# A change to a kernel

A Trainium2 kernel in Tile. Each change is traced through the code before it is run; then its result is given, and at the end why.

## The inputs

From the reference program:

~~~python
D_MODEL = 1024
BATCH = 1
SEQ = 2048
DEPTH = 1
N_Q_HEADS = 8
N_KV_HEADS = 2
HEAD_DIM = 64
ATTN_WIDTH = N_Q_HEADS * HEAD_DIM
KV_WIDTH = N_KV_HEADS * HEAD_DIM
Q_BLOCK = 128
ROPE_THETA = 10000.0
ROPE_AXIS_DIM = HEAD_DIM // 2
GRID_W = 64
SSM_WIDTH = D_MODEL // 2
SSM_GROUP = 16
SSM_GROUPS = SSM_WIDTH // SSM_GROUP
SSM_STATE = 64
N_DIRS = 2
DT_MIN = 1e-3
DT_MAX = 1e-1
LAMBDA_RE_MAX = -1e-4
MIX_WIDTH = ATTN_WIDTH + SSM_WIDTH
IN_WIDTH = ATTN_WIDTH + 2 * KV_WIDTH + SSM_WIDTH
FFN_HIDDEN = -(-8 * D_MODEL // (3 * 256)) * 256
N_MOD = 6
NORM_EPS = 1e-6
kernel_name = "hymba_style_gqa_s5_bidir_encoder"
_first_inputs = setup_inputs
_narrow_inputs = setup_inputs
~~~

The reference program's inputs, by name, type and shape:

~~~text
x: float32 [1, 2048, 1024]
c: float32 [1, 1024]
w_ada: float32 [1, 1024, 6144]
b_ada: float32 [1, 6144]
norm1: float32 [1, 1024]
w_in: float32 [1, 1024, 1280]
q_norm: float32 [1, 64]
k_norm: float32 [1, 64]
ssm_lam_re: float32 [1, 2, 32, 64]
ssm_lam_im: float32 [1, 2, 32, 64]
ssm_log_dt: float32 [1, 2, 32]
ssm_b_re: float32 [1, 2, 32, 64, 16]
ssm_b_im: float32 [1, 2, 32, 64, 16]
ssm_c_re: float32 [1, 2, 32, 16, 64]
ssm_c_im: float32 [1, 2, 32, 16, 64]
ssm_d: float32 [1, 512]
w_glu: float32 [1, 512, 512]
b_glu: float32 [1, 512]
attn_out_norm: float32 [1, 512]
ssm_out_norm: float32 [1, 512]
w_out: float32 [1, 1024, 1024]
norm2: float32 [1, 1024]
w_ffn_in: float32 [1, 1024, 5632]
w_ffn_out: float32 [1, 2816, 1024]
final_norm: float32 [1024]
~~~

## The kernel

This version passes the check below. Parts that the changes do not touch are left out, as marked.

~~~python
import numpy as np
from contextlib import ExitStack
import concourse.bass as bass
import concourse.tile as tile
from concourse import mybir
from concourse._compat import with_exitstack
F32 = mybir.dt.float32
F32R = mybir.dt.float32r
AF = mybir.ActivationFunctionType
ALU = mybir.AluOpType
AX = mybir.AxisListType
PSUM = bass.MemoryType.PSUM
DRAM = bass.MemoryType.DRAM
P = 128
D = 1024
KD = D // P
S = 16
HD = 64
NQ = 8
NKV = 2
G = 32
C = 16
ST = 64
E8 = 8
M = 256
GC = 4
NGC = G // GC
EB = 7
RATE = 4
AHEAD = 2
FH = 2816
KF = FH // P
EPS = 1e-6
TWO_PI = 2.0 * np.pi
# ... lines 35 to 37 left out
MAGIC = 12582912.0
E_F32 = float(np.float32(np.e))
E_CORR = float(1.0 - np.log(np.float64(np.float32(np.e))))
GELU_A = 0.044715
GELU_S = float(np.sqrt(2.0 / np.pi))
@with_exitstack
def tile_encoder(ctx: ExitStack, tc: tile.TileContext, I, O, stop=None, dbg=None):
    nc = tc.nc
    V = nc.vector
    A = nc.scalar
    GP = nc.gpsimd
    T = nc.tensor
    dma = nc.sync.dma_start
    dma_a = nc.scalar.dma_start
    cp = ctx.enter_context(tc.tile_pool(name="const", bufs=1))
    dp = ctx.enter_context(tc.tile_pool(name="scratch", bufs=1, space=DRAM))
    def const(shape, name, dt=F32):
        return cp.tile(shape, dt, tag=name, name=name)
    def dram(shape, name):
        return dp.tile(shape, F32, tag=name, name=name)
    ident = const([P, P], "ident")
# ... lines 59 to 62 left out
    V.memset(mhalf, -0.5)
    q_d = dram([P, S, 512], "q_d")
    k_d = dram([P, S, NKV, 2, HD], "k_d")
    u_d = dram([P, S, 512], "u_d")
    o_d = dram([P, S, 512], "o_d")
    x2_d = dram([P, S, D], "x2_d")
    bt_d = dram([NGC, P, GC * 2 * P], "bt_d")
    ck_d = dram([NGC, P, GC * 2 * P], "ck_d")
    g_d = dram([2, D], "g_d")
    ext_d = dram([G, C, 15 * C], "ext_d")
    xv = I["x"][0].rearrange("(n s) d -> n s d", s=S)
    ov = O[0].rearrange("(n s) d -> n s d", s=S) if O is not None else None
    def rstd(pool, ss, n, width, tag):
        t = pool.tile([P, n], F32, tag=tag + "a", name=tag + "a")
        GP.tensor_scalar(t, ss, 1.0 / width, EPS, op0=ALU.mult, op1=ALU.add)
        r = pool.tile([P, n], F32, tag=tag + "b", name=tag + "b")
        GP.tensor_tensor(r, t, mhalf[:, :n], op=ALU.pow)
        return r
    cols = const([P, 72], "cols")
    modc = const([P, 48], "modc")
    gain2 = const([P, KD], "gain2")
    r8 = const([P, G], "r8")
    pkv = ctx.enter_context(ExitStack())
    kv_p = pkv.enter_context(tc.tile_pool(name="kv", bufs=1))
    v_sb = kv_p.tile([P, S, NKV, HD], F32, tag="v_sb", name="v_sb")
    un = kv_p.tile([P, 2, 11, G], F32, tag="un", name="un")
    rb = kv_p.tile([P, 2, G, 8], F32, tag="rb", name="rb")
    def tt(o, a, b, op, eng=V):
        eng.tensor_tensor(o, a, b, op=op)
    MUL, ADD, SUB = ALU.mult, ALU.add, ALU.subtract
    def cmul(ore, oim, are, aim, bre, bim, t0, t1, eng=V):
        tt(t0, are, bre, MUL, eng)
        tt(t1, aim, bim, MUL, eng)
        tt(ore, t0, t1, SUB, eng)
        tt(t0, are, bim, MUL, eng)
        tt(t1, aim, bre, MUL, eng)
        tt(oim, t0, t1, ADD, eng)
    def rot_levels(rot, rt, lvs, gs, n, eng):
        for lv in lvs:
            L = 1 << lv
            x0 = un[:, 0, 3 + lv, gs].unsqueeze(2).to_broadcast([P, n, L])
            x1 = un[:, 1, 3 + lv, gs].unsqueeze(2).to_broadcast([P, n, L])
            cmul(rot[:, 0, :, L:2 * L], rot[:, 1, :, L:2 * L], rot[:, 0, :, 0:L], rot[:, 1, :, 0:L],
                 x0, x1, rt[0][:, :, 0:L], rt[1][:, :, 0:L], eng)
    with ExitStack() as p1:
        ps_tr = p1.enter_context(tc.tile_pool(name="ps_tr", bufs=2, space=PSUM))
        ps_bg = p1.enter_context(tc.tile_pool(name="ps_bg", bufs=2, space=PSUM))
        ps_mm = p1.enter_context(tc.tile_pool(name="ps_mm", bufs=1, space=PSUM))
        wp = p1.enter_context(tc.tile_pool(name="w_in", bufs=1))
        s1 = p1.enter_context(tc.tile_pool(name="s1", bufs=1))
        ap = p1.enter_context(tc.tile_pool(name="ada", bufs=4))
        sq = p1.enter_context(tc.tile_pool(name="ssm_set", bufs=1))
        tpa = p1.enter_context(tc.tile_pool(name="t1", bufs=2))
        def trp(name="bg"):
            return ps_bg.tile([P, 512], F32, tag="bg", name=name)
        gain1b = s1.tile([P, D], F32, tag="gain1b", name="gain1b")
        sh1b = s1.tile([P, D], F32, tag="sh1b", name="sh1b")
        pa = ExitStack()
        sp = pa.enter_context(tc.tile_pool(name="ssm_tmp", bufs=1))
        cc = sq.tile([P, 3, G, C], F32, tag="cc", name="cc")
        cre, cim, ncim = cc[:, 0], cc[:, 1], cc[:, 2]
        bb_ = sq.tile([P, 2, G, C], F32, tag="bb_", name="bb_")
        pcd = sq.tile([P, 2, G, E8], F32, tag="pcd", name="pcd")
        pbd = sq.tile([P, 2, G, E8], F32, tag="pbd", name="pbd")
        dcol = sq.tile([P, 8], F32, tag="dcol", name="dcol")
        dmask = sq.tile([P, C], F32, tag="dmask", name="dmask")
        ut0 = sq.tile([P, G], F32, tag="ut0", name="ut0")
        ut1 = sq.tile([P, G], F32, tag="ut1", name="ut1")
        def un_sq(i):
            a0, a1 = un[:, 0, i, :], un[:, 1, i, :]
            tt(ut0, a0, a0, MUL)
            tt(ut1, a1, a1, MUL)
            tt(un[:, 0, i + 1, :], ut0, ut1, SUB)
            V.scalar_tensor_tensor(un[:, 1, i + 1, :], a0, 2.0, a1, op0=MUL, op1=MUL)
        def un_norm(i):
            tt(ut0, un[:, 0, i, :], un[:, 0, i, :], MUL)
            tt(ut1, un[:, 1, i, :], un[:, 1, i, :], MUL)
            tt(ut0, ut0, ut1, ADD)
            V.tensor_scalar(ut0, ut0, -0.5, 1.5, op0=MUL, op1=ADD)
            for r in range(2):
                tt(un[:, r, i, :], un[:, r, i, :], ut0, MUL)
        def expand(ch, eng=V):
            gs = slice(GC * ch, GC * ch + GC)
            BS = [P, GC, E8, C]
            def w4(name):
                return sq.tile(BS, F32, tag=name, name=name)
            def e_(x):
                return x[:, gs].unsqueeze(3).to_broadcast(BS)
            def c_(x):
                return x[:, gs].unsqueeze(2).to_broadcast(BS)
            u0, u1, bre, bim = w4("u0"), w4("u1"), w4("bre"), w4("bim")
            ck = sq.tile([P, GC, 2, E8, C], F32, tag="ck", name="ck")
# ... lines 155 to 165 left out
            bt = sq.tile([P, GC, 2, P], F32, tag="bt", name="bt")
# ... lines 167 to 175 left out
            bbp = sq.tile([P, 2, GC, 64], F32, tag="bbp", name="bbp")
# ... lines 177 to 191 left out
            esb = sq.tile([P, 144], F32, tag="esb", name="esb")
# ... lines 193 to 198 left out
        with pa:
            cn = s1.tile([KD, P], F32, tag="cn", name="cn", bufs=1)
            dma(cn, I["c"].rearrange("b (k p) -> (b k) p", p=P))
            nr = s1.tile([72, P], F32, tag="nr", name="nr", bufs=1)
# ... lines 203 to 205 left out
            th = s1.tile([KD, P], F32, tag="cth", name="cth", bufs=1)
            A.activation(th, cn, AF.Tanh, scale=0.5)
            cs2 = s1.tile([KD, P], F32, tag="cs2", name="cs2", bufs=1)
# ... lines 209 to 212 left out
            cz = s1.tile([P, KD, 32], F32, tag="cz", name="cz", bufs=1)
# ... lines 214 to 217 left out
            def ada_chunk(c0, w):
                wa = ap.tile([P, KD, w], F32, tag="wa", name="wa")
                dma(wa, wada[:, :, c0:c0 + w])
                pa_ = trp("ps_ada")
                for k in range(KD):
                    q = k % 4
                    T.matmul(pa_[32 * q:32 * q + 32, 0:w], cz[:, k, :], wa[:, k, :],
                             start=k < 4, stop=k >= 4, tile_position=(0, 32 * q))
                mr = ap.tile([P, w], F32, tag="mr", name="mr", bufs=2)
                A.copy(mr, pa_[:, 0:w])
                vec, off = c0 // D, c0 % D
                gs = slice(off, off + w)
                gb = {0: sh1b, 1: gain1b, 2: g_d[0:1], 5: g_d[1:2]}.get(vec)
                pc = trp("ps_modc")
                if gb is None:
                    i0 = c0 // P
                    n = w // P
                    for i in range(n):
                        T.matmul(pc[:, i:i + 1], mr[:, P * i:P * (i + 1)], ones[:, 0:1], start=True, stop=True)
                    V.tensor_tensor(modc[:, i0:i0 + n], pc[:, 0:n], cols[:, 24 + i0:24 + i0 + n], op=ALU.add)
                else:
                    bb = ap.tile([P, w], F32, tag="bb", name="bb", bufs=2)
                    dma(bb, I["b_ada"][0:1, c0:c0 + w].to_broadcast([P, w]))
                    T.matmul(pc[:, 0:w], ones, mr, start=True, stop=True)
                    gv = gb[:, gs] if vec < 2 else bb
                    V.tensor_tensor(gv, pc[:, 0:w], bb, op=ALU.add)
                    if vec >= 2:
                        dma(gb[:, gs], bb[0:1])
                    if vec == 1:
                        nb = ap.tile([P, w], F32, tag="nb", name="nb", bufs=1)
                        dma(nb, I["norm1"][0:1, gs].to_broadcast([P, w]))
                        V.scalar_tensor_tensor(gb[:, gs], gb[:, gs], 1.0, nb, op0=ALU.add, op1=ALU.mult)
                if vec == 4 and off + w == D:
                    V.scalar_tensor_tensor(gain2, modc[:, 32:40], 1.0, cols[:, 8:16], op0=ALU.add, op1=ALU.mult)
            for j in list(range(8, 16)) + list(range(8)):
                ada_chunk(P * j, P)
            whi = wp.tile([P, KD, 1280], F32R, tag="whi", name="whi")
            wlo = wp.tile([P, KD, 1280], F32R, tag="wlo", name="wlo")
            for k in range(KD):
                wr = ap.tile([P, 1280], F32, tag="wa", name="w_in_raw")
# ... lines 258 to 260 left out
            gn = tpa.tile([P, 2, HD], F32, tag="gn", name="gn", bufs=1)
            for i, nm in enumerate(("q_norm", "k_norm")):
                dma(gn[:, i], I[nm].to_broadcast([P, HD]))
            def in_prep(s):
                xt = tpa.tile([P, D], F32, tag="xt", name="xt", bufs=2)
                dma(xt, xv[:, s, :])
                rc = tpa.tile([P, 2, HD], F32, tag="rc", name="rc", bufs=2)
                dma(rc[:, 0], I["rope_cos"][:, s, :])
                dma(rc[:, 1], I["rope_sin"][:, s, :])
                ta = tpa.tile([P, 2, 2, HD], F32, tag="ta", name="ta")
# ... lines 271 to 274 left out
                ht = tpa.tile([P, 2, KD, P], F32R, tag="ht", name="ht", bufs=2)
                ss = tpa.tile([P, 1], F32, tag="ss", name="ss", bufs=2)
# ... lines 277 to 280 left out
                for h in range(2):
                    pt = ps_tr.tile([P, 512], F32, tag="tr", name="ps_tr")
# ... lines 283 to 290 left out
            lam = sp.tile([G, 2, 2, ST], F32, tag="lam", name="lam")
            for i, nm in enumerate(("ssm_lam_re", "ssm_lam_im")):
                dma_a(lam[:, i], I[nm][0].rearrange("d g p -> g d p"))
            ldt = sp.tile([P, G], F32, tag="ldt", name="ldt")
            for d in range(2):
                dma_a(ldt[ST * d:ST * d + ST, :], I["ssm_log_dt"][0, d:d + 1, :].to_broadcast([ST, G]))
            braw = sq.tile([P, 2, G, C], F32, tag="bt", name="braw")
# ... lines 298 to 300 left out
            craw = sq.tile([P, 2, 4, 2, ST], F32, tag="ck", name="craw")
# ... lines 302 to 308 left out
            def st(name, n=G):
                return sp.tile([P, n], F32, tag=name, name=name)
# ... lines 311 to 365 left out
            tb0 = sq.tile([P, G, C], F32, tag="u0", name="tb0")
            tb1 = sq.tile([P, G, C], F32, tag="u1", name="tb1")
# ... lines 368 to 370 left out
            pw = sp.tile([P, 2, G, 9], F32, tag="pw", name="pw")
            tp0 = sp.tile([P, G, 4], F32, tag="tp0", name="tp0")
            tp1 = sp.tile([P, G, 4], F32, tag="tp1", name="tp1")
# ... lines 374 to 391 left out
            pb0 = sq.tile([P, 2, G, E8], F32, tag="bim", name="pb0")
            tq0 = sq.tile([P, G, E8], F32, tag="u0", name="tq0")
            tq1 = sq.tile([P, G, E8], F32, tag="bre", name="tq1")
# ... lines 395 to 399 left out
            ph = sp.tile([P, G], F32, tag="ph", name="ph")
# ... lines 401 to 404 left out
        def in_main(s, ht, ta):
            pz = []
            for i, (c0, c1) in enumerate(((0, 512), (512, 768), (768, 1280))):
                pp = ps_mm.tile([P, 512], F32, tag=f"mm{i}", name=f"ps_z{i}", bufs=2 if i == 0 else 1)
# ... lines 409 to 415 left out
            us = tb.tile([P, 512], F32, tag="us", name="us", bufs=1)
# ... lines 417 to 419 left out
            ssq = tpa.tile([P, 10], F32, tag="ssq", name="ssq")
            jk = tb.tile([P, HD], F32, tag="jk", name="jk")
# ... lines 422 to 425 left out
            for i, (src, n, off) in enumerate(((pq, NQ, 0), (pk, NKV, NQ))):
                w = n * HD
                a = tb.tile([P, 512], F32, tag="ra", name="ra", bufs=1)
                b = tb.tile([P, 512], F32, tag="rb", name="rbb", bufs=1)
# ... lines 430 to 437 left out
                if i == 0:
                    qo = tb.tile([P, NQ, HD], F32, tag="sqr", name="qo", bufs=1)
# ... lines 440 to 442 left out
                else:
                    ko = tb.tile([P, NKV, 2, HD], F32, tag="ko", name="ko", bufs=1)
                    for u in range(2):
                        tt(ko[:, :, u], a[:, 0:w].rearrange("q (h e) -> q h e", e=HD), rr.unsqueeze(2).to_broadcast([P, n, HD]), MUL)
                    dma(k_d[:, s], ko)
        def bg_ada():
            for j in range(16, 48):
                ada_chunk(P * j, P)
                yield
        def bg_expand():
            for ch in range(NGC):
                yield from expand(ch)
        def bg_rot():
            for i in range(3, 10):
                un_sq(i)
                if i % 2 == 0:
                    un_norm(i + 1)
                yield
            V.memset(rb[:, 0, :, 0], 1.0)
            V.memset(rb[:, 1, :, 0], 0.0)
            rt = [sq.tile([P, G, 4], F32, tag=f"rt{i}", name="rbt") for i in range(2)]
            for lv in range(3):
                rot_levels(rb, rt, (lv,), slice(0, G), G, V)
                yield
        tb = p1.enter_context(tc.tile_pool(name="tb", bufs=1))
        bgs = [(bg_ada(), 2), (bg_expand(), 3), (bg_rot(), 1)]
# ... lines 469 to 480 left out
    if stop == "1":
        for k, v in (("q_d", q_d), ("k_d", k_d), ("u_d", u_d), ("bt_d", bt_d), ("ck_d", ck_d), ("ext_d", ext_d), ("v_sb", v_sb), ("modc", modc[:, 24:40])):
            dma(dbg[k], v)
        return
    NB = 4
    p23 = ctx.enter_context(ExitStack())
    gp_ = p23.enter_context(tc.tile_pool(name="g2", bufs=1))
    g2t = gp_.tile([P, S, 512], F32, tag="g2t", name="g2t")
    MUL, ADD, SUB = ALU.mult, ALU.add, ALU.subtract
    with ExitStack() as p2:
        ps_m = p2.enter_context(tc.tile_pool(name="ps_m", bufs=1, space=PSUM))
        ps_1 = p2.enter_context(tc.tile_pool(name="ps_1", bufs=3, space=PSUM))
        ps_s = p2.enter_context(tc.tile_pool(name="ps_s", bufs=2, space=PSUM))
        ps_o = p2.enter_context(tc.tile_pool(name="ps_o", bufs=1, space=PSUM))
        kp = p2.enter_context(tc.tile_pool(name="kp", bufs=1))
        at = p2.enter_context(tc.tile_pool(name="at", bufs=2))
        sm = p2.enter_context(tc.tile_pool(name="sm", bufs=1))
        def misc(name, tag="am"):
            return ps_m.tile([P, 512], F32, tag=tag, name=name)
        lo, hi = slice(0, HD), slice(HD, P)
        ka = [kp.tile([P, S * P], F32R, tag=f"ka{i}", name=f"ka{i}") for i in range(NKV)]
        kb = [kp.tile([P, S * P], F32R, tag=f"kb{i}", name=f"kb{i}") for i in range(NKV)]
        for i in range(NKV):
            GP.memset(kb[i][hi].bitcast(F32), 1.0)
        mn = [kp.tile([P, 8, HD], F32, tag=f"mn{i}", name=f"mn{i}") for i in range(2)]
        for t in mn:
            GP.memset(t, 0.0)
        for g in range(8):
            kd = at.tile([P, 2, NKV, P], F32, tag="ot", name="kd")
            dma(kd, k_d[:, 2 * g:2 * g + 2].rearrange("n s h u e -> n s h (u e)"))
            pt = misc("ps_kt", "am" if g % 2 else "sm")
            for i in range(NKV):
                for j in range(2):
                    T.transpose(pt[:, P * (2 * i + j):P * (2 * i + j + 1)], kd[:, j, i], ident)
            for i in range(NKV):
                cs_ = slice(256 * g, 256 * g + 256)
                pi = pt[:, 256 * i:256 * i + 256]
                A.copy(ka[i][:, cs_], pi)
                V.tensor_sub(kb[i][lo, cs_], pi[lo], ka[i][lo, cs_])
        units = {}
        def prep_q(u):
            b, hp = divmod(u, 4)
            qt = at.tile([P, 4, P], F32, tag="qt", name="qt")
            dma(qt, q_d[:, 4 * b:4 * b + 4, P * hp:P * hp + P])
            yield
            pt = misc("ps_qt")
            for j in range(4):
                T.transpose(pt[:, P * j:P * (j + 1)], qt[:, j], ident)
            qa = [at.tile([P, 512], F32R, tag=f"qa{h}", name=f"qa{h}", bufs=3) for h in range(2)]
            qb = [at.tile([P, 512], F32R, tag=f"qb{h}", name=f"qb{h}", bufs=3) for h in range(2)]
            A.copy(qa[0][lo], pt[lo])
            V.tensor_sub(qa[0][hi], pt[lo], qa[0][lo])
            A.copy(qb[0][lo], pt[lo])
            yield
            A.copy(qa[1][hi], pt[hi])
            V.tensor_sub(qa[1][hi], pt[hi], qa[1][hi])
            A.copy(qa[1][lo], pt[hi])
            A.copy(qb[1][lo], pt[hi])
            units[u] = (qa, qb)
            yield
        def prep_max(u):
            kv = (u % 4) // 2
            qa, qb = units[u]
            mx = at.tile([P, 8, 4], F32, tag="mx", name="mx")
            for h in range(2):
                for j in range(4):
                    for f in range(4):
                        p1_ = ps_1.tile([P, 512], F32, tag="s1", name="ps_s1")
# ... lines 549 to 551 left out
            m8 = at.tile([P, 8], F32, tag="m8", name="m8")
# ... lines 553 to 561 left out
        def finish(u, po, acc):
            b, hp = divmod(u, 4)
            ot = at.tile([P, 512], F32, tag="ot", name="ot")
# ... lines 565 to 572 left out
            rc = at.tile([P, 8], F32, tag="rcp", name="rcp")
# ... lines 574 to 578 left out
            on = at.tile([P, 8, HD], F32, tag="ot", name="on")
# ... lines 580 to 582 left out
        def run(g, n):
            for _ in range(n):
                if next(g, g) is g:
                    return
        def unit(u, bg, fin):
# ... lines 588 to 590 left out
            po = ps_o.tile([P, 512], F32, tag="po", name="ps_o")
            acc = [[at.tile([P, 512], F32, tag=f"acc{h}{e}", name=f"acc{h}{e}", bufs=2) for e in range(2)] for h in range(2)]
            es = [[None] * S for _ in range(2)]
            def pv(k):
                for h in range(2):
                    e_ = es[h][k]
                    T.matmul(po[HD * h:HD * h + HD], v_sb[:, k, kv, :], e_, start=k == 0, stop=k == S - 1)
                    if k in (1, 3):
                        (V if k == 1 else GP).tensor_tensor(acc[h][k // 2], es[h][k - 1], e_, op=ADD)
                    elif k > 3:
                        w = 0 if k % 5 in (0, 2) else 1
                        (V if w == 0 else GP).tensor_tensor(acc[h][w], acc[h][w], e_, op=ADD)
            for k in range(S):
                ks = slice(P * k, P * (k + 1))
                for h in range(2):
                    st_ = ps_s.tile([P, 512], F32, tag="st", name="ps_st")
                    T.matmul(st_, ka[kv][:, ks], qa[h], start=True, stop=False)
                    T.matmul(st_, kb[kv][:, ks], qb[h], start=False, stop=True)
                    e_ = at.tile([P, 512], F32, tag="e", name="e_", bufs=EB)
# ... lines 610 to 618 left out
        def prep_all():
            for u in range(16):
                for g in (prep_q(u), prep_max(u)):
                    for _ in g:
                        yield u
            yield 16
        stream = prep_all()
        at_u = [0]
        def advance(u, n):
            while at_u[0] <= u or (n > 0 and at_u[0] <= min(u + 2, 15)):
                at_u[0] = next(stream)
                n -= 1
        rots = {}
        def rot_chunk(c):
            gs = slice(GC * c, GC * c + GC)
            rot = sm.tile([P, 2, GC, M], F32, tag="rotl", name="rotl", bufs=2)
            for r in range(2):
                A.copy(rot[:, r, :, 0:8], rb[:, r, gs, :])
            for lv in range(3, 8):
                rt = [sm.tile([P, GC, M // 2], F32, tag=t, name="rt") for t in ("yx", "y2")]
                rot_levels(rot, rt, (lv,), gs, GC, GP)
                yield
            rots[c] = rot
        def ssm_chunk(c):
            W = GC * C
            gs = slice(GC * c, GC * c + GC)
            uc = sm.tile([P, S, W], F32, tag="st1", name="uc")
            dma(uc, u_d[:, :, W * c:W * (c + 1)])
            bt = sm.tile([P, GC, 2, P], F32, tag="btl", name="btl")
            dma(bt, bt_d[c].rearrange("q (g r x) -> q g r x", g=GC, r=2))
            ck = sm.tile([P, GC, 2, P], F32, tag="ckl", name="ckl")
            dma(ck, ck_d[c].rearrange("q (g r x) -> q g r x", g=GC, r=2))
            tp = sm.tile([P, GC, P], F32, tag="tp", name="tp")
# ... lines 652 to 654 left out
            uv = sm.tile([P, GC, 2, E8, C], F32, tag="st0", name="uv")
            for h in range(2):
                A.copy(uv[:, :, h], uc[:, E8 * h:E8 * (h + 1)].rearrange("q s (g c) -> q g s c", c=C)[:, :, ::-1, :])
            ut = sm.tile([P, GC, 2, P], F32, tag="ut", name="ut")
# ... lines 659 to 665 left out
            xs = sm.tile([P, 2, GC, M], F32, tag="xs", name="xs")
# ... lines 667 to 673 left out
            t0 = sm.tile([P, GC, M], F32, tag="st0", name="st0")
            t1 = sm.tile([P, GC, M], F32, tag="st1", name="st1")
            ys = sm.tile([P, 2, GC, M], F32, tag="ys", name="ys")
# ... lines 677 to 685 left out
            r0 = sm.tile([P, GC, M], F32, tag="r0", name="r0")
# ... lines 687 to 690 left out
            N_ = GC * M
# ... lines 692 to 709 left out
            for h in range(GC // 2):
# ... lines 711 to 717 left out
                yx = sm.tile([P, 512], F32, tag="yx", name="yx")
                A.copy(yx, py)
                y2 = sm.tile([P, 512], F32, tag="y2", name="y2")
# ... lines 721 to 730 left out
        def bg_ssm():
            run(rot_chunk(0), 99)
            for c in range(NGC):
                rg = rot_chunk(c + 1) if c + 1 < NGC else iter(())
                for i, _ in enumerate(ssm_chunk(c)):
                    if i % 3 == 0:
                        run(rg, 1)
                    yield
                run(rg, 99)
# ... lines 740 to 751 left out
    with ExitStack() as p3:
        ps_t = p3.enter_context(tc.tile_pool(name="ps_t", bufs=3, space=PSUM))
        ps_z = p3.enter_context(tc.tile_pool(name="ps_z", bufs=1, space=PSUM))
        ps_y = p3.enter_context(tc.tile_pool(name="ps_y", bufs=4, space=PSUM))
        w3 = p3.enter_context(tc.tile_pool(name="w3", bufs=1))
        t3 = p3.enter_context(tc.tile_pool(name="t3", bufs=2))
        wg = [w3.tile([P, 4, 512], F32R, tag=f"wg{i}", name=f"wg{i}") for i in range(2)]
        wo = [w3.tile([P, KD, D], F32R, tag=f"wo{i}", name=f"wo{i}") for i in range(2)]
        g1b = w3.tile([P, D], F32, tag="g1b", name="g1b")
        dma(g1b, g_d[0:1].to_broadcast([P, D]))
        hb = w3.tile([P, 512], F32, tag="hb", name="hb")
        dma(hb, I["b_glu"].to_broadcast([P, 512]))
        V.tensor_scalar(hb, hb, 0.5, None, op0=MUL)
        for k in range(4):
            raw = t3.tile([P, 512], F32, tag="wraw", name="wg_raw")
            dma(raw, I["w_glu"][0, P * k:P * (k + 1), :])
            A.copy(wg[0][:, k], raw)
            V.tensor_sub(wg[1][:, k], raw, wg[0][:, k])
        for k in range(KD):
            raw = t3.tile([P, D], F32, tag="wraw", name="wo_raw")
            dma(raw, I["w_out"][0, P * k:P * (k + 1), :])
            gcol = cols[:, 16 + k:17 + k]
            A.activation(wo[0][:, k], raw, AF.Copy, scale=gcol)
            V.scalar_tensor_tensor(wo[1][:, k], raw, gcol, wo[0][:, k], op0=MUL, op1=SUB)
        def split_t(src, n, dst):
            for h in range(n // 4):
                pt = ps_t.tile([P, 512], F32, tag="t", name="ps_t")
                for k in range(4):
                    T.transpose(pt[:, P * k:P * (k + 1)], src[4 * h + k], ident)
                hi = dst[:, 0, 4 * h:4 * h + 4].rearrange("q k t -> q (k t)")
                A.copy(hi, pt)
                V.tensor_sub(dst[:, 1, 4 * h:4 * h + 4].rearrange("q k t -> q (k t)"), pt, hi)
        def mm3(out, lhs, rhs, ks, cs_):
            n, last = 0, 3 * len(ks) - 1
            for k in ks:
                for (a, w) in ((0, 0), (1, 0), (0, 1)):
                    T.matmul(out, lhs[:, a, k], rhs[w][:, k, cs_], start=n == 0, stop=n == last)
                    n += 1
        def mix_tile(s):
            yt = t3.tile([P, 2, 4, P], F32R, tag="yt", name="yt")
            split_t([g2t[:, s, P * k:P * (k + 1)] for k in range(4)], 4, yt)
            pz = ps_z.tile([P, 512], F32, tag="z", name="ps_z")
            mm3(pz, yt, wg, range(4), slice(0, 512))
            zt = t3.tile([P, 512], F32, tag="zt", name="zt")
            V.scalar_tensor_tensor(zt, pz, 0.25, hb, op0=MUL, op1=ADD)
            A.activation(zt, zt, AF.Tanh)
            mx = t3.tile([P, D], F32, tag="mixt", name="mixt")
            dma(mx[:, 0:512], o_d[:, s, :])
            V.scalar_tensor_tensor(mx[:, 512:D], zt, 1.0, g2t[:, s, :], op0=ADD, op1=MUL)
            jk = t3.tile([P, D], mybir.dt.bfloat16, tag="jk", name="jk3")
            ss = t3.tile([P, 2], F32, tag="ss", name="ss3")
            A.activation(jk[:, 0:512], mx[:, 0:512], AF.Square, accum_out=ss[:, 0:1])
            A.activation(jk[:, 512:D], mx[:, 512:D], AF.Square, accum_out=ss[:, 1:2])
            r = t3.tile([P, 2], F32, tag="ra", name="r3")
            GP.tensor_scalar(r[:, 0:1], ss[:, 0:1], 1.0 / 512, EPS, op0=MUL, op1=ADD)
            GP.tensor_scalar(r[:, 1:2], ss[:, 1:2], 1.0 / 512, 16.0 * EPS, op0=MUL, op1=ADD)
            rr = t3.tile([P, 2], F32, tag="rb", name="rr3")
            GP.tensor_tensor(rr, r, mhalf[:, 0:2], op=ALU.pow)
            for i in range(2):
                V.tensor_scalar(mx[:, 512 * i:512 * i + 512], mx[:, 512 * i:512 * i + 512], rr[:, i:i + 1], None, op0=MUL)
            mt = t3.tile([P, 2, KD, P], F32R, tag="mt", name="mt", bufs=AHEAD + 1)
            split_t([mx[:, P * k:P * (k + 1)] for k in range(KD)], KD, mt)
            return mt
        def out_tile(s, mt):
            xt = t3.tile([P, D], F32, tag="xt3", name="xt3")
            dma(xt, xv[:, s, :])
            tm = t3.tile([P, D], F32, tag="tm", name="tm")
            for f in range(2):
                fs = slice(512 * f, 512 * f + 512)
                py = ps_y.tile([P, 512], F32, tag="y", name="ps_y")
                mm3(py, mt, wo, range(KD), fs)
                V.tensor_tensor(tm[:, fs], py, g1b[:, fs], op=MUL)
            (GP if s % 2 else V).tensor_tensor(xt, xt, tm, op=ADD)
            dma(x2_d[:, s, :], xt)
            jk = t3.tile([P, D], mybir.dt.bfloat16, tag="jk", name="jk3")
            ss2 = t3.tile([P, 1], F32, tag="ss2", name="ss2")
            A.activation(jk, xt, AF.Square, accum_out=ss2)
            r2 = t3.tile([P, 1], F32, tag="r2", name="r2")
            GP.tensor_scalar(r2, ss2, 1.0 / D, EPS, op0=MUL, op1=ADD)
            GP.tensor_tensor(rs2[:, s:s + 1], r2, mhalf[:, 0:1], op=ALU.pow)
        mts = {}
        for s in range(S + AHEAD):
            if s < S:
                mts[s] = mix_tile(s)
            if s >= AHEAD:
# ... lines 837 to 842 left out
    ps_t = ctx.enter_context(tc.tile_pool(name="ps_t4", bufs=2, space=PSUM))
    ps_h = ctx.enter_context(tc.tile_pool(name="ps_h", bufs=1, space=PSUM))
    ps_f = ctx.enter_context(tc.tile_pool(name="ps_f", bufs=1, space=PSUM))
    w4 = ctx.enter_context(tc.tile_pool(name="w4", bufs=3))
    a4 = ctx.enter_context(tc.tile_pool(name="a4", bufs=1))
    t4 = ctx.enter_context(tc.tile_pool(name="t4", bufs=2))
    g2b = a4.tile([P, D], F32, tag="g2b", name="g2b")
    dma(g2b, g_d[1:2].to_broadcast([P, D]))
    fnb = a4.tile([P, D], F32, tag="fnb", name="fnb")
    dma(fnb, I["final_norm"].unsqueeze(0).to_broadcast([P, D]))
    wfi = I["w_ffn_in"][0].rearrange("(k p) f -> p k f", p=P)
    wfo = I["w_ffn_out"][0].rearrange("(k p) f -> p k f", p=P)
    def weight(src, n, cnt):
        raw = w4.tile([P, n, src.shape[2]], F32, tag="raw", name="w_raw")
        dma(raw, src)
        hi = w4.tile([P, n, src.shape[2]], F32R, tag="whi", name="w_hi")
        lo = w4.tile([P, n, src.shape[2]], F32R, tag="wlo", name="w_lo")
        A.copy(hi, raw)
        (GP if cnt % 4 == 3 else V).tensor_sub(lo, raw, hi)
        return hi, lo
    def ffn_prep(b):
        ht = a4.tile([P, 2, KD, 512], F32R, tag="ht4", name="ht4")
        xs = []
        for j in range(4):
            xt = t4.tile([P, D], F32, tag="x2n", name="x2n", bufs=4)
            dma(xt, x2_d[:, 4 * b + j, :])
            A.activation(xt, xt, AF.Copy, scale=rs2[:, 4 * b + j:4 * b + j + 1])
            xs.append(xt)
        for k in range(KD):
            pt = ps_t.tile([P, 512], F32, tag="t4", name="ps_t4")
            for j in range(4):
                T.transpose(pt[:, P * j:P * (j + 1)], xs[j][:, P * k:P * (k + 1)], ident)
            tf = t4.tile([P, 512], F32, tag="tf", name="tf")
            V.tensor_scalar(tf, pt, gain2[:, k:k + 1], modc[:, 24 + k:25 + k], op0=MUL, op1=ADD)
            A.copy(ht[:, 0, k], tf)
            V.tensor_sub(ht[:, 1, k], tf, ht[:, 0, k])
        return ht
    def ffn_in(ht):
        act = [a4.tile([P, KF, 512], F32R, tag=f"act{i}", name=f"act{i}") for i in range(2)]
        for f in range(KF):
            ph = []
            for i, c0 in enumerate((P * f, FH + P * f)):
                hi, lo = weight(wfi[:, :, c0:c0 + P], KD, i)
                pp = ps_h.tile([P, 512], F32, tag=f"h{i}", name=f"ps_h{i}")
                n = 0
                for k in range(KD):
                    for (w, a) in ((hi, 0), (hi, 1), (lo, 0)):
                        T.matmul(pp, w[:, k], ht[:, a, k], start=n == 0, stop=n == 23)
                        n += 1
                ph.append(pp)
            th = t4.tile([P, 512], F32, tag="th", name="th4")
            A.activation(th, ph[0], AF.Tanh, scale=0.5)
            V.scalar_tensor_tensor(th, th, 1.0, ph[0], op0=ADD, op1=MUL)
            tf = t4.tile([P, 512], F32, tag="tf", name="tf2")
            V.scalar_tensor_tensor(tf, th, 0.5, ph[1], op0=MUL, op1=MUL)
            A.copy(act[0][:, f], tf)
            GP.tensor_sub(act[1][:, f], tf, act[0][:, f])
        return act
    def ffn_out(act, h, xrs):
        hs_ = slice(512 * h, 512 * h + 512)
        pf = [ps_f.tile([P, 512], F32, tag=f"f{j}", name=f"ps_f{j}") for j in range(4)]
        for f2 in range(KF // 2):
            hi, lo = weight(wfo[:, 2 * f2:2 * f2 + 2, hs_], 2, f2)
            for e in range(2):
                f = 2 * f2 + e
                for j in range(4):
                    js = slice(P * j, P * (j + 1))
                    T.matmul(pf[j], act[0][:, f, js], hi[:, e], start=f == 0, stop=False)
                    T.matmul(pf[j], act[1][:, f, js], hi[:, e], start=False, stop=False)
                    T.matmul(pf[j], act[0][:, f, js], lo[:, e], start=False, stop=f == KF - 1)
        for j in range(4):
            tf = t4.tile([P, 512], F32, tag="th", name="ty")
            V.tensor_tensor(tf, pf[j], g2b[:, hs_], op=MUL)
            GP.tensor_tensor(xrs[j][:, hs_], xrs[j][:, hs_], tf, op=ADD)
    def last_norm(s, x2):
        ss = t4.tile([P, 1], F32, tag="ss4", name="ss4")
        jk = t4.tile([P, D], mybir.dt.bfloat16, tag="tf", name="jk4")
        A.activation(jk, x2, AF.Square, accum_out=ss)
        r = rstd(t4, ss, 1, D, "r4")
        V.scalar_tensor_tensor(x2, x2, r, fnb, op0=MUL, op1=MUL)
        dma(ov[:, s, :], x2)
    ht = ffn_prep(0)
    for b in range(4):
        act = ffn_in(ht)
        xrs = []
        for j in range(4):
            xr = t4.tile([P, D], F32, tag="x2r", name="x2r", bufs=4)
# ... lines 930 to 950 left out
_INS = ["x", "c", "w_ada", "b_ada", "norm1", "w_in", "q_norm", "k_norm", "ssm_lam_re", "ssm_lam_im", "ssm_log_dt",
        "ssm_b_re", "ssm_b_im", "ssm_c_re", "ssm_c_im", "ssm_d", "w_glu", "b_glu", "attn_out_norm", "ssm_out_norm",
        "w_out", "norm2", "w_ffn_in", "w_ffn_out", "final_norm"]
def kernel(**inputs):
# ... lines 955 to 958 left out
    for name, a in [(n, np.ascontiguousarray(inputs[n])) for n in _INS] + list(constants().items()):
        arrays[f"in_{name}_dram"] = a
        aps[name] = nc.dram_tensor(f"in_{name}_dram", a.shape, mybir.dt.from_np(a.dtype), kind="ExternalInput").ap()
    out = nc.dram_tensor("out_0_dram", (1, S * P, D), F32, kind="ExternalOutput").ap()
# ... lines 963 to 967 left out
~~~

## The check

Each version is built for the chip and then run in the instruction-level simulator with its race detector on. The run must end, and the outputs must be finite and agree with the reference within bounds. A version can fail by a data race, a semaphore race, a deadlock, NaN or inf, wrong values, a read of memory that it has not written, or a refusal by the build. The simulator fills memory that was never written with NaN and refuses most reads of bytes that still belong to an earlier tile. Tile gives a tile its slot at its first write; tiles of one tag take their slots in the order in which the code first writes them, while other ready work may be reordered; a deadlock over slots is found when the kernel is built. The race detector takes semaphore waits and drains, with what follows from them, as order. Queue order serves between TensorE's matmuls and transposes, except in the row-tile case below; on another engine it does not order a compute instruction's write after an earlier compute instruction's read, whatever the distance. It also counts as data races, when nothing orders them, two engines on one PSUM bank and 32-partition quadrant, reads included; two matmuls from different row tiles of one tiling mode into one bank and quadrant; and two Pool instructions in which different Q7 cores both read or both write the same 16 partitions, the cores being counted from each operand's start partition. A wait on an engine's compute instruction covers its earlier compute instructions. Most reads of SBUF or PSUM bytes last written under another tensor's name are refused, padding included.

## Change 1, to the kernel above

~~~diff
--- before.py
+++ after.py
@@ -49,7 +49,7 @@
     T = nc.tensor
     dma = nc.sync.dma_start
     dma_a = nc.scalar.dma_start
-    cp = ctx.enter_context(tc.tile_pool(name="const", bufs=1))
+    cp = ctx.enter_context(tc.tile_pool(name="const", bufs=1, reuse_waits="tile"))
     dp = ctx.enter_context(tc.tile_pool(name="scratch", bufs=1, space=DRAM))
     def const(shape, name, dt=F32):
         return cp.tile(shape, dt, tag=name, name=name)
@@ -62,7 +62,6 @@
     mhalf = const([P, 16], "mhalf")
     V.memset(mhalf, -0.5)
     q_d = dram([P, S, 512], "q_d")
-    k_d = dram([P, S, NKV, 2, HD], "k_d")
     u_d = dram([P, S, 512], "u_d")
     o_d = dram([P, S, 512], "o_d")
     x2_d = dram([P, S, D], "x2_d")
@@ -83,10 +82,13 @@
     gain2 = const([P, KD], "gain2")
     r8 = const([P, G], "r8")
     pkv = ctx.enter_context(ExitStack())
-    kv_p = pkv.enter_context(tc.tile_pool(name="kv", bufs=1))
+    kv_p = pkv.enter_context(tc.tile_pool(name="kv", bufs=1, reuse_waits="tile"))
     v_sb = kv_p.tile([P, S, NKV, HD], F32, tag="v_sb", name="v_sb")
     un = kv_p.tile([P, 2, 11, G], F32, tag="un", name="un")
     rb = kv_p.tile([P, 2, G, 8], F32, tag="rb", name="rb")
+    pk = ctx.enter_context(ExitStack())
+    k_p = pk.enter_context(tc.tile_pool(name="k", bufs=1, side="right", reuse_waits="tile"))
+    k_sb = k_p.tile([P, S, NKV, HD], F32, tag="k_sb", name="k_sb")
     def tt(o, a, b, op, eng=V):
         eng.tensor_tensor(o, a, b, op=op)
     MUL, ADD, SUB = ALU.mult, ALU.add, ALU.subtract
@@ -105,20 +107,20 @@
             cmul(rot[:, 0, :, L:2 * L], rot[:, 1, :, L:2 * L], rot[:, 0, :, 0:L], rot[:, 1, :, 0:L],
                  x0, x1, rt[0][:, :, 0:L], rt[1][:, :, 0:L], eng)
     with ExitStack() as p1:
-        ps_tr = p1.enter_context(tc.tile_pool(name="ps_tr", bufs=2, space=PSUM))
-        ps_bg = p1.enter_context(tc.tile_pool(name="ps_bg", bufs=2, space=PSUM))
-        ps_mm = p1.enter_context(tc.tile_pool(name="ps_mm", bufs=1, space=PSUM))
-        wp = p1.enter_context(tc.tile_pool(name="w_in", bufs=1))
-        s1 = p1.enter_context(tc.tile_pool(name="s1", bufs=1))
-        ap = p1.enter_context(tc.tile_pool(name="ada", bufs=4))
-        sq = p1.enter_context(tc.tile_pool(name="ssm_set", bufs=1))
-        tpa = p1.enter_context(tc.tile_pool(name="t1", bufs=2))
+        ps_tr = p1.enter_context(tc.tile_pool(name="ps_tr", bufs=2, space=PSUM, reuse_waits="tile"))
+        ps_bg = p1.enter_context(tc.tile_pool(name="ps_bg", bufs=2, space=PSUM, reuse_waits="tile"))
+        ps_mm = p1.enter_context(tc.tile_pool(name="ps_mm", bufs=1, space=PSUM, reuse_waits="tile"))
+        wp = p1.enter_context(tc.tile_pool(name="w_in", bufs=1, reuse_waits="tile"))
+        s1 = p1.enter_context(tc.tile_pool(name="s1", bufs=1, reuse_waits="tile"))
+        ap = p1.enter_context(tc.tile_pool(name="ada", bufs=4, reuse_waits="tile"))
+        sq = p1.enter_context(tc.tile_pool(name="ssm_set", bufs=1, reuse_waits="tile"))
+        tpa = p1.enter_context(tc.tile_pool(name="t1", bufs=2, reuse_waits="tile"))
         def trp(name="bg"):
             return ps_bg.tile([P, 512], F32, tag="bg", name=name)
         gain1b = s1.tile([P, D], F32, tag="gain1b", name="gain1b")
         sh1b = s1.tile([P, D], F32, tag="sh1b", name="sh1b")
         pa = ExitStack()
-        sp = pa.enter_context(tc.tile_pool(name="ssm_tmp", bufs=1))
+        sp = pa.enter_context(tc.tile_pool(name="ssm_tmp", bufs=1, reuse_waits="tile"))
         cc = sq.tile([P, 3, G, C], F32, tag="cc", name="cc")
         cre, cim, ncim = cc[:, 0], cc[:, 1], cc[:, 2]
         bb_ = sq.tile([P, 2, G, C], F32, tag="bb_", name="bb_")
@@ -441,10 +443,7 @@
                         A.activation(qo[:, h], a[:, HD * h:HD * h + HD], AF.Copy, scale=rr[:, h:h + 1])
                     dma(q_d[:, s, :], qo.rearrange("q h e -> q (h e)"))
                 else:
-                    ko = tb.tile([P, NKV, 2, HD], F32, tag="ko", name="ko", bufs=1)
-                    for u in range(2):
-                        tt(ko[:, :, u], a[:, 0:w].rearrange("q (h e) -> q h e", e=HD), rr.unsqueeze(2).to_broadcast([P, n, HD]), MUL)
-                    dma(k_d[:, s], ko)
+                    tt(k_sb[:, s], a[:, 0:w].rearrange("q (h e) -> q h e", e=HD), rr.unsqueeze(2).to_broadcast([P, n, HD]), MUL)
         def bg_ada():
             for j in range(16, 48):
                 ada_chunk(P * j, P)
@@ -464,8 +463,8 @@
             for lv in range(3):
                 rot_levels(rb, rt, (lv,), slice(0, G), G, V)
                 yield
-        tb = p1.enter_context(tc.tile_pool(name="tb", bufs=1))
-        bgs = [(bg_ada(), 2), (bg_expand(), 3), (bg_rot(), 1)]
+        tb = p1.enter_context(tc.tile_pool(name="tb", bufs=1, reuse_waits="tile"))
+        bgs = [(bg_ada(), 3), (bg_expand(), 3), (bg_rot(), 1)]
         nxt = prep0
         for s in range(S):
             cur = nxt
@@ -479,22 +478,21 @@
             for _ in g:
                 pass
     if stop == "1":
-        for k, v in (("q_d", q_d), ("k_d", k_d), ("u_d", u_d), ("bt_d", bt_d), ("ck_d", ck_d), ("ext_d", ext_d), ("v_sb", v_sb), ("modc", modc[:, 24:40])):
+        for k, v in (("q_d", q_d), ("u_d", u_d), ("bt_d", bt_d), ("ck_d", ck_d), ("ext_d", ext_d), ("v_sb", v_sb), ("modc", modc[:, 24:40])):
             dma(dbg[k], v)
         return
     NB = 4
     p23 = ctx.enter_context(ExitStack())
-    gp_ = p23.enter_context(tc.tile_pool(name="g2", bufs=1))
+    gp_ = p23.enter_context(tc.tile_pool(name="g2", bufs=1, reuse_waits="tile"))
     g2t = gp_.tile([P, S, 512], F32, tag="g2t", name="g2t")
     MUL, ADD, SUB = ALU.mult, ALU.add, ALU.subtract
     with ExitStack() as p2:
-        ps_m = p2.enter_context(tc.tile_pool(name="ps_m", bufs=1, space=PSUM))
-        ps_1 = p2.enter_context(tc.tile_pool(name="ps_1", bufs=3, space=PSUM))
-        ps_s = p2.enter_context(tc.tile_pool(name="ps_s", bufs=2, space=PSUM))
-        ps_o = p2.enter_context(tc.tile_pool(name="ps_o", bufs=1, space=PSUM))
-        kp = p2.enter_context(tc.tile_pool(name="kp", bufs=1))
-        at = p2.enter_context(tc.tile_pool(name="at", bufs=2))
-        sm = p2.enter_context(tc.tile_pool(name="sm", bufs=1))
+        ps_m = p2.enter_context(tc.tile_pool(name="ps_m", bufs=1, space=PSUM, reuse_waits="tile"))
+        ps_1 = p2.enter_context(tc.tile_pool(name="ps_1", bufs=3, space=PSUM, reuse_waits="tile"))
+        ps_s = p2.enter_context(tc.tile_pool(name="ps_s", bufs=2, space=PSUM, reuse_waits="tile"))
+        ps_o = p2.enter_context(tc.tile_pool(name="ps_o", bufs=1, space=PSUM, reuse_waits="tile"))
+        sm = p2.enter_context(tc.tile_pool(name="sm", bufs=1, reuse_waits="tile"))
+        kp = p2.enter_context(tc.tile_pool(name="kp", bufs=1, reuse_waits="tile"))
         def misc(name, tag="am"):
             return ps_m.tile([P, 512], F32, tag=tag, name=name)
         lo, hi = slice(0, HD), slice(HD, P)
@@ -505,18 +503,17 @@
         mn = [kp.tile([P, 8, HD], F32, tag=f"mn{i}", name=f"mn{i}") for i in range(2)]
         for t in mn:
             GP.memset(t, 0.0)
-        for g in range(8):
-            kd = at.tile([P, 2, NKV, P], F32, tag="ot", name="kd")
-            dma(kd, k_d[:, 2 * g:2 * g + 2].rearrange("n s h u e -> n s h (u e)"))
+        for g in range(4):
             pt = misc("ps_kt", "am" if g % 2 else "sm")
-            for i in range(NKV):
-                for j in range(2):
-                    T.transpose(pt[:, P * (2 * i + j):P * (2 * i + j + 1)], kd[:, j, i], ident)
-            for i in range(NKV):
-                cs_ = slice(256 * g, 256 * g + 256)
-                pi = pt[:, 256 * i:256 * i + 256]
-                A.copy(ka[i][:, cs_], pi)
-                V.tensor_sub(kb[i][lo, cs_], pi[lo], ka[i][lo, cs_])
+            for j in range(4):
+                T.transpose(pt[:, P * j:P * (j + 1)], k_sb[:, 4 * g + j].rearrange("q h e -> q (h e)"), ident)
+            cs_ = slice(512 * g, 512 * g + 512)
+            for i, own in enumerate((lo, hi)):
+                for half in (lo, hi):
+                    A.copy(ka[i][half, cs_], pt[own])
+                V.tensor_sub(kb[i][lo, cs_], pt[own], ka[i][own, cs_])
+        pk.close()
+        at = p2.enter_context(tc.tile_pool(name="at", bufs=2, reuse_waits="tile"))
         units = {}
         def prep_q(u):
             b, hp = divmod(u, 4)
@@ -750,29 +747,35 @@
         return
     rs2 = const([P, S], "rs2")
     with ExitStack() as p3:
-        ps_t = p3.enter_context(tc.tile_pool(name="ps_t", bufs=3, space=PSUM))
-        ps_z = p3.enter_context(tc.tile_pool(name="ps_z", bufs=1, space=PSUM))
-        ps_y = p3.enter_context(tc.tile_pool(name="ps_y", bufs=4, space=PSUM))
-        w3 = p3.enter_context(tc.tile_pool(name="w3", bufs=1))
-        t3 = p3.enter_context(tc.tile_pool(name="t3", bufs=2))
-        wg = [w3.tile([P, 4, 512], F32R, tag=f"wg{i}", name=f"wg{i}") for i in range(2)]
-        wo = [w3.tile([P, KD, D], F32R, tag=f"wo{i}", name=f"wo{i}") for i in range(2)]
-        g1b = w3.tile([P, D], F32, tag="g1b", name="g1b")
-        dma(g1b, g_d[0:1].to_broadcast([P, D]))
-        hb = w3.tile([P, 512], F32, tag="hb", name="hb")
+        ps_y = p3.enter_context(tc.tile_pool(name="ps_y", bufs=2, space=PSUM, reuse_waits="tile"))
+        ps_z = p3.enter_context(tc.tile_pool(name="ps_z", bufs=1, space=PSUM, reuse_waits="tile"))
+        ps_t = p3.enter_context(tc.tile_pool(name="ps_t", bufs=2, space=PSUM, reuse_waits="tile"))
+        m3 = p3.enter_context(tc.tile_pool(name="m3", bufs=2, reuse_waits="tile"))
+        mt3 = p3.enter_context(tc.tile_pool(name="mt3", bufs=AHEAD + 1, reuse_waits="tile"))
+        w3 = p3.enter_context(tc.tile_pool(name="w3", bufs=1, reuse_waits="tile"))
+        t3 = p3.enter_context(tc.tile_pool(name="t3", bufs=2, reuse_waits="tile"))
+        wg = [m3.tile([P, 4, 512], F32R, tag=f"wg{i}", name=f"wg{i}", bufs=1) for i in range(2)]
+        hb = m3.tile([P, 512], F32, tag="hb", name="hb", bufs=1)
         dma(hb, I["b_glu"].to_broadcast([P, 512]))
         V.tensor_scalar(hb, hb, 0.5, None, op0=MUL)
         for k in range(4):
-            raw = t3.tile([P, 512], F32, tag="wraw", name="wg_raw")
+            raw = m3.tile([P, 512], F32, tag="wraw", name="wg_raw")
             dma(raw, I["w_glu"][0, P * k:P * (k + 1), :])
             A.copy(wg[0][:, k], raw)
             V.tensor_sub(wg[1][:, k], raw, wg[0][:, k])
+        wo = ([], [])
         for k in range(KD):
-            raw = t3.tile([P, D], F32, tag="wraw", name="wo_raw")
-            dma(raw, I["w_out"][0, P * k:P * (k + 1), :])
-            gcol = cols[:, 16 + k:17 + k]
-            A.activation(wo[0][:, k], raw, AF.Copy, scale=gcol)
-            V.scalar_tensor_tensor(wo[1][:, k], raw, gcol, wo[0][:, k], op0=MUL, op1=SUB)
+            for i in range(2):
+                wo[i].append(w3.tile([P, D], F32R, tag=f"wo{i}{k}", name=f"wo{i}{k}"))
+        g1b = w3.tile([P, D], F32, tag="g1b", name="g1b")
+        def load_wo():
+            dma(g1b, g_d[0:1].to_broadcast([P, D]))
+            for k in range(KD):
+                raw = m3.tile([P, D], F32, tag="wraw", name="wo_raw")
+                dma(raw, I["w_out"][0, P * k:P * (k + 1), :])
+                gcol = cols[:, 16 + k:17 + k]
+                A.activation(wo[0][k], raw, AF.Copy, scale=gcol)
+                V.scalar_tensor_tensor(wo[1][k], raw, gcol, wo[0][k], op0=MUL, op1=SUB)
         def split_t(src, n, dst):
             for h in range(n // 4):
                 pt = ps_t.tile([P, 512], F32, tag="t", name="ps_t")
@@ -785,17 +788,17 @@
             n, last = 0, 3 * len(ks) - 1
             for k in ks:
                 for (a, w) in ((0, 0), (1, 0), (0, 1)):
-                    T.matmul(out, lhs[:, a, k], rhs[w][:, k, cs_], start=n == 0, stop=n == last)
+                    T.matmul(out, lhs[:, a, k], rhs[w][k][:, cs_], start=n == 0, stop=n == last)
                     n += 1
         def mix_tile(s):
-            yt = t3.tile([P, 2, 4, P], F32R, tag="yt", name="yt")
+            yt = m3.tile([P, 2, 4, P], F32R, tag="yt", name="yt")
             split_t([g2t[:, s, P * k:P * (k + 1)] for k in range(4)], 4, yt)
             pz = ps_z.tile([P, 512], F32, tag="z", name="ps_z")
-            mm3(pz, yt, wg, range(4), slice(0, 512))
-            zt = t3.tile([P, 512], F32, tag="zt", name="zt")
+            mm3(pz, yt, [[w[:, k] for k in range(4)] for w in wg], range(4), slice(0, 512))
+            zt = m3.tile([P, 512], F32, tag="zt", name="zt")
             V.scalar_tensor_tensor(zt, pz, 0.25, hb, op0=MUL, op1=ADD)
             A.activation(zt, zt, AF.Tanh)
-            mx = t3.tile([P, D], F32, tag="mixt", name="mixt")
+            mx = m3.tile([P, D], F32, tag="mixt", name="mixt")
             dma(mx[:, 0:512], o_d[:, s, :])
             V.scalar_tensor_tensor(mx[:, 512:D], zt, 1.0, g2t[:, s, :], op0=ADD, op1=MUL)
             jk = t3.tile([P, D], mybir.dt.bfloat16, tag="jk", name="jk3")
@@ -809,7 +812,7 @@
             GP.tensor_tensor(rr, r, mhalf[:, 0:2], op=ALU.pow)
             for i in range(2):
                 V.tensor_scalar(mx[:, 512 * i:512 * i + 512], mx[:, 512 * i:512 * i + 512], rr[:, i:i + 1], None, op0=MUL)
-            mt = t3.tile([P, 2, KD, P], F32R, tag="mt", name="mt", bufs=AHEAD + 1)
+            mt = mt3.tile([P, 2, KD, P], F32R, tag="mt", name="mt")
             split_t([mx[:, P * k:P * (k + 1)] for k in range(KD)], KD, mt)
             return mt
         def out_tile(s, mt):
@@ -833,6 +836,8 @@
         for s in range(S + AHEAD):
             if s < S:
                 mts[s] = mix_tile(s)
+            if s == 0:
+                load_wo()
             if s >= AHEAD:
                 out_tile(s - AHEAD, mts.pop(s - AHEAD))
     p23.close()
@@ -840,16 +845,15 @@
     if stop == "3":
         dma(dbg["x2_d"], x2_d)
         return
-    ps_t = ctx.enter_context(tc.tile_pool(name="ps_t4", bufs=2, space=PSUM))
-    ps_h = ctx.enter_context(tc.tile_pool(name="ps_h", bufs=1, space=PSUM))
-    ps_f = ctx.enter_context(tc.tile_pool(name="ps_f", bufs=1, space=PSUM))
-    w4 = ctx.enter_context(tc.tile_pool(name="w4", bufs=3))
-    a4 = ctx.enter_context(tc.tile_pool(name="a4", bufs=1))
-    t4 = ctx.enter_context(tc.tile_pool(name="t4", bufs=2))
+    ps_h = ctx.enter_context(tc.tile_pool(name="ps_h", bufs=1, space=PSUM, reuse_waits="tile"))
+    ps_t = ctx.enter_context(tc.tile_pool(name="ps_t4", bufs=2, space=PSUM, reuse_waits="tile"))
+    ps_f = ctx.enter_context(tc.tile_pool(name="ps_f", bufs=1, space=PSUM, reuse_waits="tile"))
+    h4 = ctx.enter_context(tc.tile_pool(name="h4", bufs=1, reuse_waits="tile"))
+    w4 = ctx.enter_context(tc.tile_pool(name="w4", bufs=3, reuse_waits="tile"))
+    a4 = ctx.enter_context(tc.tile_pool(name="a4", bufs=1, reuse_waits="tile"))
+    t4 = ctx.enter_context(tc.tile_pool(name="t4", bufs=2, reuse_waits="tile"))
     g2b = a4.tile([P, D], F32, tag="g2b", name="g2b")
-    dma(g2b, g_d[1:2].to_broadcast([P, D]))
     fnb = a4.tile([P, D], F32, tag="fnb", name="fnb")
-    dma(fnb, I["final_norm"].unsqueeze(0).to_broadcast([P, D]))
     wfi = I["w_ffn_in"][0].rearrange("(k p) f -> p k f", p=P)
     wfo = I["w_ffn_out"][0].rearrange("(k p) f -> p k f", p=P)
     def weight(src, n, cnt):
@@ -861,10 +865,10 @@
         (GP if cnt % 4 == 3 else V).tensor_sub(lo, raw, hi)
         return hi, lo
     def ffn_prep(b):
-        ht = a4.tile([P, 2, KD, 512], F32R, tag="ht4", name="ht4")
+        ht = h4.tile([P, 2, KD, 512], F32R, tag="ht4", name="ht4")
         xs = []
         for j in range(4):
-            xt = t4.tile([P, D], F32, tag="x2n", name="x2n", bufs=4)
+            xt = h4.tile([P, D], F32, tag="x2n", name="x2n", bufs=4)
             dma(xt, x2_d[:, 4 * b + j, :])
             A.activation(xt, xt, AF.Copy, scale=rs2[:, 4 * b + j:4 * b + j + 1])
             xs.append(xt)
@@ -872,7 +876,7 @@
             pt = ps_t.tile([P, 512], F32, tag="t4", name="ps_t4")
             for j in range(4):
                 T.transpose(pt[:, P * j:P * (j + 1)], xs[j][:, P * k:P * (k + 1)], ident)
-            tf = t4.tile([P, 512], F32, tag="tf", name="tf")
+            tf = h4.tile([P, 512], F32, tag="tf", name="tf", bufs=2)
             V.tensor_scalar(tf, pt, gain2[:, k:k + 1], modc[:, 24 + k:25 + k], op0=MUL, op1=ADD)
             A.copy(ht[:, 0, k], tf)
             V.tensor_sub(ht[:, 1, k], tf, ht[:, 0, k])
@@ -893,10 +897,9 @@
             th = t4.tile([P, 512], F32, tag="th", name="th4")
             A.activation(th, ph[0], AF.Tanh, scale=0.5)
             V.scalar_tensor_tensor(th, th, 1.0, ph[0], op0=ADD, op1=MUL)
-            tf = t4.tile([P, 512], F32, tag="tf", name="tf2")
-            V.scalar_tensor_tensor(tf, th, 0.5, ph[1], op0=MUL, op1=MUL)
-            A.copy(act[0][:, f], tf)
-            GP.tensor_sub(act[1][:, f], tf, act[0][:, f])
+            V.scalar_tensor_tensor(th, th, 0.5, ph[1], op0=MUL, op1=MUL)
+            A.copy(act[0][:, f], th)
+            GP.tensor_sub(act[1][:, f], th, act[0][:, f])
         return act
     def ffn_out(act, h, xrs):
         hs_ = slice(512 * h, 512 * h + 512)
@@ -916,12 +919,14 @@
             GP.tensor_tensor(xrs[j][:, hs_], xrs[j][:, hs_], tf, op=ADD)
     def last_norm(s, x2):
         ss = t4.tile([P, 1], F32, tag="ss4", name="ss4")
-        jk = t4.tile([P, D], mybir.dt.bfloat16, tag="tf", name="jk4")
+        jk = t4.tile([P, D], mybir.dt.bfloat16, tag="th", name="jk4")
         A.activation(jk, x2, AF.Square, accum_out=ss)
         r = rstd(t4, ss, 1, D, "r4")
         V.scalar_tensor_tensor(x2, x2, r, fnb, op0=MUL, op1=MUL)
         dma(ov[:, s, :], x2)
     ht = ffn_prep(0)
+    dma(g2b, g_d[1:2].to_broadcast([P, D]))
+    dma(fnb, I["final_norm"].unsqueeze(0).to_broadcast([P, D]))
     for b in range(4):
         act = ffn_in(ht)
         xrs = []
~~~

### Trace

1. Hunks in order.
 - All pools gain `reuse_waits="tile"`; `k_d` goes.
 - A right-side pool `k` with `k_sb` [128,16,2,64] F32, 8192 B per partition, is added.
 - `in_main` drops `ko` (1024 B) and its DMA, and writes `k_sb[:, s]` by one Vector multiply.
 - `bg_ada` runs 3 per turn instead of 2.
 - Phase 2: `sm` opens before `kp`; `at` opens after `pk.close()`; the key loop becomes 4 trips of 4 transposes.
 - Phase 3: PSUM pools become y 2, z 1, t 2; tiles split among `m3`, `mt3`, `w3`, `t3`; `wo` becomes 16 tiles `wo{i}{k}`; `load_wo()` runs at s==0.
 - Phase 4: pool `h4` holds `ht4`, `x2n` and one `tf`; `ffn_in` works in place in `th`; `jk4` takes tag `th`; the loads of `g2b` and `fnb` move after `ffn_prep(0)`.

2. `reuse_waits="tile"` and `side="right"`. By their names, one makes a reuse of released space wait on the tiles that held it, and the other picks the end of SBUF. The Trainium skill does not say. Nothing printed shows an access that would be left unordered, so this remains a residual uncertainty and not a finding.

3. Are all of `k_sb`'s bytes written before they are read? `tt(k_sb[:, s], a[:, 0:w]..., rr..., MUL)` has n = 2 and w = 128 in the else branch, so the shapes are [128,2,64] on both sides. s = 0 fills bytes 0..511, s = 7 fills 3584..4095, s = 15 fills 7680..8191. The loop `for s in range(S)` covers 16 tiles; the call lines are partly left out, but `v_sb` and `q_d` use the same s. The reader is `k_sb[:, 4 * g + j]`, reaching 15 at g = 3, j = 3, under the same tile name. The removed DMA pair had only its own tracked waits; the new write-then-transpose dependency goes through a tile, so Tile sets the semaphore.

4. Does the key layout stay the same? The old code transposed [128, (u e)] per head, giving K_i in both partition halves, with tile s at columns 256g + 128j = 128s. The new transpose of (h e) = 128 columns puts head 0 in rows 0..63 and head 1 in rows 64..127, at 128j within the bank.
 - g = 0: `cs_` 0..511 holds tiles 0..3. g = 2: 1024..1535 holds tiles 8..11. g = 3: 1536..2047 holds tiles 12..15.
 - i = 0, own = lo: `ka[0]` lo and hi both receive `pt[lo]`. i = 1: both halves receive `pt[hi]`.
 - `kb[i][lo]` = `pt[own]` − `ka[i][own]`, and `ka[i][own]` is the rounded copy of those very rows.
 
 The values match the old ones. `kb` hi keeps its memset of 1.0, which no new line touches.

5. Is the shifted subtraction legal? `V.tensor_sub(kb[1][lo, cs_], pt[hi], ka[1][hi, cs_])` has one PSUM and one SBUF input, both from partition 64, and its output is at partition 0. The Trainium skill's PSUM page allows one PSUM tensor input per VectorE instruction, which this respects. Its VectorE page puts the hang on two SBUF inputs in different quadrants; here only one is in SBUF. The copy `A.copy(ka[1][lo], pt[hi])` shifts partitions just as the kept line `A.copy(qa[1][lo], pt[hi])` does.

6. Can ACT and Vector meet on `pt`'s bank? The copies for i = 1 could overlap the subtraction for i = 0, both reading one bank. Tile serializes pairs of two engines on one bank within a tensor, so the reads are ordered. Tags alternate sm, am, sm, am, each with one slot; g = 2 waits for g = 0's readers, all issued earlier in the code. No cycle arises.

7. Does closing `pk` early break pool nesting or space? `pk` holds only the right-side pool. The left stack at that point is const, kv, g2, sm, kp, and nothing else printed opens on the right, so the close is last-in-first-out there. `at` opens afterwards; no line between uses `at`, since `kd` is gone. Phase 2 space once `at` exists is unchanged: `kd` shared tag `ot` at 2048 B with `on` and `ot`. Before that point `at` (about 62 KiB) is absent while `k_sb` adds 8 KiB.

8. Does phase 1 still fit? Growth is 8192 − 1024 = 7168 B. Visible bytes:
 - const 1792 (with `ones` taken as 512)
 - kv 8192 + 2816 + 2048 = 13056
 - w_in 81920
 - s1 8192 + 2048 + 1024 = 11264
 - ada 20480 + 1024 + 1024 + 512 = 23040
 - ssm_set 34720 (cc 6144, bb_ 4096, pcd and pbd 4096, small 352, four 2048, ck 4096, bt 4096, bbp 2048, esb 576, rt 1024)
 - t1 8192 + 1024 + 2048 + 512 + 16384, with the small ones about 28250
 - tb without `ko` 2048·4 + 256 = 8448
 - `k_sb` 8192
 
 The sum is about 210680 B. The SBUF page gives about 208 KiB usable, so about 2,100 B remain before padding and the small `rstd` tiles, a few hundred bytes. `ssm_tmp` stands where `tb` later does; its printed tiles are 5120 B, leaving room for dozens of 128 B `st` tiles. Lines left out could add more, so the total is tight and not fully provable; what is printed fits.

9. `bg_ada` at 3. It has 32 chunks, needing 11 turns instead of 16. Each chunk takes two `bg` tiles and finishes with them before `yield`, so consecutive chunks release in order. `mr` and `bb` have two slots, each released by readers inside its own chunk. More chunks per turn change interleaving only. Modulation results are consumed after the phase.

10. Phase 3 PSUM is 2 + 1 + 2 = 5 banks. `out_tile` takes two `y` tiles, each released by the `tm` multiply before the next but one. `mm3` now uses `rhs[w][k][:, cs_]`: for `wg`, `w[:, k]` is [128,512] cut 0:512; for `wo[w][k]`, [128,1024] cut by `fs`. Both give 512 columns, one bank, with starts and stops as before.

11. Is `wo` written before use? `load_wo()` runs in trip s = 0 after `mix_tile(0)`; the first `out_tile(0, ...)` is at s = 2. It fills `wo[0][k]`, `wo[1][k]` for k = 0..7 and `g1b`. `wraw` has two slots: four `wg` raws, then eight `wo` raws, each released by a copy and a Vector op. `mt` has 3 slots: tiles 0, 1, 2 are first written before `out_tile(0)`; tile 3 at s = 3 follows it. Tile 17 never exists, and the last `out_tile(15)` comes at s = 17. No slot cycle.

12. Phase 4 PSUM: 2 + 2 + 4 = 8 banks. Space: `tf` moves from `t4` to `h4` at the same 2 × 2048; `x2n` and `ht4` move unchanged; `jk4` is 1024 bf16 = 2048 B, equal to `th`'s slot. The total does not grow.

13. In-place `th`: `(th + 1) * ph[0]`, then `(th * 0.5) * ph[1]`, has the same value as `tf` had, with one PSUM input each. `act[0]` and `act[1]` read `th` afterwards; the next `th4`, `ty` or `jk4` waits for the release. `jk4` is never read.

14. `g2b` and `fnb` are loaded before `ffn_in(ht)`; their readers `ffn_out` and `last_norm` come later. `g_d` rows were written in phase 1.

15. Weighing: no certain fault appears. The riskiest new access is `kb[1][lo]` from `pt[own]` and `ka[i][own, cs_]`, closed by `for half in (lo, hi): A.copy(ka[i][half, cs_], pt[own])`. The tight phase 1 space is the leading doubt, then the unseen pool option. The forecast is a pass.

Verdict before the run: it passes the check (chance of passing: 83 in 100).

### Result

The version passed the check.

## Why change 1 passed

A near version was refused by the build:

~~~text
ValueError: Not enough space for pool "t4" with 24.1875 kb per partition, max_allocated=0 in MemoryType.SB. There was 22.09375 kb per partition left
  Pool allocated at kernel.py:857
  line 973, in kernel: tile_encoder(tc, aps, out)
~~~

From that version to this one (the hunks that bear on the fault; 11 others are left out):

~~~diff
--- before.py
+++ after.py
@@ -901,8 +898,7 @@
             A.activation(th, ph[0], AF.Tanh, scale=0.5)
             V.scalar_tensor_tensor(th, th, 1.0, ph[0], op0=ADD, op1=MUL)
-            tf = t4.tile([P, 512], F32, tag="tf", name="tf2")
-            V.scalar_tensor_tensor(tf, th, 0.5, ph[1], op0=MUL, op1=MUL)
-            A.copy(act[0][:, f], tf)
-            GP.tensor_sub(act[1][:, f], tf, act[0][:, f])
+            V.scalar_tensor_tensor(th, th, 0.5, ph[1], op0=MUL, op1=MUL)
+            A.copy(act[0][:, f], th)
+            GP.tensor_sub(act[1][:, f], th, act[0][:, f])
         return act
     def ffn_out(act, h, xrs):
@@ -924,5 +920,5 @@
     def last_norm(s, x2):
         ss = t4.tile([P, 1], F32, tag="ss4", name="ss4")
-        jk = t4.tile([P, D], mybir.dt.bfloat16, tag="tf", name="jk4")
+        jk = t4.tile([P, D], mybir.dt.bfloat16, tag="th", name="jk4")
         A.activation(jk, x2, AF.Square, accum_out=ss)
         r = rstd(t4, ss, 1, D, "r4")
~~~

The place where the near version ran out is the last pool, `t4`. `ffn_prep` now takes its `tf` from `h4` (2 × 2048 B). The total stays level only if `t4` then holds no `tf` tag at all.

The near version already had `h4`, yet kept `tf = t4.tile([P, 512], F32, tag="tf", name="tf2")` and `jk4` under `tag="tf"`. Its `t4` held `x2r` 4 × 4096 B, `th` 2 × 2048 B and `tf` 2 × 2048 B, which is 24 KiB. The three small tags `ss4`, `r4a` and `r4b`, two slots each padded to 32 B, add 192 B. That gives the message's 24.1875 KiB against 22.09375 KiB left.

This version writes `V.scalar_tensor_tensor(th, th, 0.5, ph[1], op0=MUL, op1=MUL)` in place and gives `jk4` the tag `th`. `t4` drops to 20.1875 KiB, leaving 1.90625 KiB. The rule, from the message, is that a pool must fit the space left per partition; that each tag costs its slots times its largest tile comes from the tile rules, and the count agrees.

The reuse is sound. `A.copy(act[0][:, f], th)` and the `GP.tensor_sub` read `th` after the in-place write, Tile orders them, `jk4` is 2048 B like the other `th` tiles, and nothing reads it.

On a chip. No chip run of this version is shown, and a pass in the simulator leaves that open.

The trace in hindsight. Steps 12 and 13 decided it: "The total does not grow" and the in-place `th`. Step 12 did not add up `t4`; its margin is 1.90625 KiB. Step 15 ranked the key copies and phase 1 space first instead, though no run shows either failing.

Step 1, "All pools gain `reuse_waits="tile"`", is false: the DRAM pool `scratch` is not changed. Step 8, "its printed tiles are 5120 B", is false: `lam` 1024, `ldt` 128, `pw` 2304, `tp0` and `tp1` 512 each, `ph` 128 make 4608 B. Step 9, "Modulation results are consumed after the phase", is false: the `gain2` line in `ada_chunk` reads `modc[:, 32:40]` inside phase 1.

Step 2 guessed at `reuse_waits` and `side`; steps 3, 8 and 9 leaned on left-out lines. The pass settles that both options build and check clean here, and that phase 1 fits.

To carry over. When a tag's tile moves to another pool, check that every other user of that tag in the old pool moves or is merged too, and add up the last pool's tags times slots against the space left.
